# A change to a kernel

A Trainium2 kernel in Tile. Each change is traced through the code before it is run; then its result is given, and at the end why.

## The inputs

From the reference program:

~~~python
D_MODEL = 2048
BATCH = 1
SEQ = 256
DEPTH = 2
N_MIXERS = 2
N_GDN_LAYERS = (DEPTH + 1) // 2
N_DSA_LAYERS = DEPTH // 2
GDN_QK_HEADS = 16
GDN_V_HEADS = 32
GDN_DK = 128
GDN_DV = 128
GDN_CONV = 4
GDN_CHUNK = 64
GDN_QK_W = GDN_QK_HEADS * GDN_DK
GDN_V_W = GDN_V_HEADS * GDN_DV
GDN_IN_W = 2 * GDN_QK_W + 2 * GDN_V_W + 2 * GDN_V_HEADS
DSA_HEADS = 16
DSA_KV_HEADS = 4
DSA_GROUP = DSA_HEADS // DSA_KV_HEADS
DSA_DH = 128
IDX_HEADS = 16
IDX_DIM = 128
TOPK_MAX = 256
Q_BLOCK = 128
DSA_IN_W = DSA_HEADS * DSA_DH + 2 * DSA_KV_HEADS * DSA_DH + IDX_HEADS * IDX_DIM + IDX_DIM + IDX_HEADS
N_BUCKETS = 32
MAX_DISTANCE = 128
D_FF = 5120
FFN_CONV = 3
PLE_DIM = 256
DN_ALPHA = (2.0 * DEPTH) ** 0.25
DN_BETA = (8.0 * DEPTH) ** -0.25
LN_EPS = 1e-5
RMS_EPS = 1e-6
kernel_name = "hybrid_gdn_dsa_convglu_deepnorm"
~~~

The reference program's inputs, by name, type and shape:

~~~text
x: float32 [1, 256, 2048]
p: float32 [2, 1, 256, 256]
gdn_w_in: float32 [1, 2048, 12352]
gdn_conv_w: float32 [1, 4, 8192]
gdn_a_log: float32 [1, 32]
gdn_dt_bias: float32 [1, 32]
gdn_norm_g: float32 [1, 128]
gdn_w_o: float32 [1, 4096, 2048]
dsa_w_in: float32 [1, 2048, 5264]
dsa_kidx_ln_g: float32 [1, 128]
dsa_kidx_ln_b: float32 [1, 128]
dsa_w_o: float32 [1, 2048, 2048]
rel_bias: float32 [32, 16]
ln1_g: float32 [2, 2048]
ln1_b: float32 [2, 2048]
ffn_w_gate: float32 [2, 2048, 5120]
ffn_w_up: float32 [2, 2048, 5120]
ffn_conv_w: float32 [2, 3, 5120]
ffn_w_down: float32 [2, 5120, 2048]
ln2_g: float32 [2, 2048]
ln2_b: float32 [2, 2048]
ple_w_proj: float32 [2, 256, 2048]
ple_w_gate: float32 [2, 2048, 2048]
~~~

## The kernel

This version passes the check below. Parts that the changes do not touch are left out, as marked.

~~~python
import math
from contextlib import ExitStack
import numpy as np
import concourse.bass as bass
from concourse import mybir
F32 = mybir.dt.float32
F32R = mybir.dt.float32r
I32 = mybir.dt.int32
AF = mybir.ActivationFunctionType
ALU = mybir.AluOpType
PSUM = bass.MemoryType.PSUM
DRAM = bass.MemoryType.DRAM
P = 128
S = 256
D = 2048
KT = D // P
D_FF = 5120
ALPHA = 4.0 ** 0.25
LN_EPS = 1e-5
RMS_EPS = 1e-6
BIG = 3.0e38
SENT = -3.4e38
NR = 383
W_AHEAD = 1000
C_IDENT, C_TRI, C_QMIN, C_CMIN, C_CAUSAL, C_XINIT = 0, 128, 256, 384, 512, 640
B_ROWS, B_COLS, B_LEFT = 43, 12, 22
B_FROM = (0, 42, 85, P)
N_CONST = C_XINIT + B_COLS * B_ROWS
def constants():
# ... lines 30 to 44 left out
    return c, (np.arange(32)[:, None] == b[None, :]).astype(np.float32)
def bcast(ap, n, axis):
    dims = [list(x) for x in ap.ap]
    dims.insert(axis, [0, n])
    return bass.AP(tensor=ap.tensor, offset=ap.offset, ap=dims)
class Trunk:
    def __init__(self, nc, tc, ctx, t):
        self.low_last = False
        self.nc, self.tc, self.t = nc, tc, t
        pool = lambda **k: ctx.enter_context(tc.tile_pool(**k))
# ... lines 55 to 62 left out
        self.dr = pool(name="dr", bufs=2, space=DRAM)
        self.ident = self.const.tile([P, P], F32, tag="ident", name="ident")
        nc.sync.dma_start(out=self.ident, in_=t["cst"][:, C_IDENT:C_IDENT + P])
        cst = self.cst = self.cp.tile([P, C_XINIT - P], F32, tag="cst", name="cst")
# ... lines 67 to 70 left out
        self.xT = self.xtp.tile([P, KT, 2, S], F32R, tag="xT", name="xT")
        self.first, self.ready = (), {}
    def after(self, ins, to, sync=False):
        kind = mybir.DependencyClass.Sync if sync else mybir.DependencyClass.NoSync
        self.tc.add_manual_dep(ins.ins, to.ins.name, mybir.DependencyInfo(kind, mybir.DependencyReason.DATA),
                               reason="order")
    def weights(self, src, rows, nk, *cols, own=None):
# ... lines 78 to 82 left out
        raw = self.wp.tile(shape, F32, tag="raw", name="raw")
# ... lines 84 to 88 left out
        hi, lo = own or (self.hl.tile(shape, F32R, tag=k, name=k) for k in ("hi", "lo"))
        with self.tc.high_priority(offset=W_AHEAD):
# ... lines 91 to 98 left out
    def early(self, *args, own=None):
        src, rows, nk, *cols = args
        self.ready[src.tensor.name, src.offset, rows, tuple(cols)] = self.weights(*args, own=own)
    def gemm_t_steps(self, src, c0, n, x, done, kt=KT):
        nc = self.nc
        for c in range(c0, c0 + n, 256):
            w = min(256, c0 + n - c)
            nt = [(o, min(P, w - o)) for o in range(0, w, P)]
            ps = [self.mm.tile([P, 512], F32, tag="mm", name="mm_ps") for _ in nt]
            nk = 1024 // w
            for k0 in range(0, kt, nk):
# ... lines 110 to 125 left out
                if k0 + nk < kt:
                    yield
            for (o, m), q in zip(nt, ps):
                done((c - c0 + o) // P, q[:m, :])
            yield
    def gemm_steps(self, src, c0, n, x, kt, done, also=(), end=1, held=None, pin=False):
        nc = self.nc
        cols = ((c0, n), *also)
        n = sum(m for _, m in cols)
        ps = [self.mm.tile([P, 512], F32, tag="mm", name="b_ps") for _ in range(2)]
        nk = min(1 << (1024 // n).bit_length() - 1, kt)
        starts = list(range(0, kt, nk))
        for group in [[k0] for k0 in starts[:-end]] + [starts[-end:]]:
            last = group[-1] == starts[-1]
            parts = []
            for k0 in group:
                m = min(nk, kt - k0)
                hi, lo = self.weights(src, k0 * P, m, *cols)
                parts += [(k0 + k, hi[:, k, :], lo[:, k, :]) for k in range(m)]
            if last and held is not None:
                held()
            behind = self.last if last and (pin or held is not None) else None
            for halves in ((0,), (1,)) if last else (range(2),):
                for k, hi, lo in parts:
                    for a in halves:
                        xh, xl = (x(k)[:, j, a * P:(a + 1) * P] for j in range(2))
                        ins = nc.tensor.matmul(ps[a][:, :n], xh, hi, start=k == 0, stop=False)
                        if behind is not None:
                            self.after(ins, behind)
                        self.before = nc.tensor.matmul(ps[a][:, :n], xl, hi, start=False, stop=False)
                for k, hi, lo in parts:
                    for a in halves:
                        self.last = nc.tensor.matmul(ps[a][:, :n], x(k)[:, 0, a * P:(a + 1) * P], lo,
                                                     start=False, stop=k == kt - 1)
                if last:
                    done(a, ps[a][:, :n])
            yield
    def parted(self, pool, name, n):
        a = self.big.tile([P, 32, 2, S], F32R, tag="big", name=name + "A")
        b = pool.tile([P, n - 32, 2, S], F32R, tag=name + "B", name=name + "B") if n > 32 else None
        return lambda k: a[:, k] if k < 32 else b[:, k - 32]
    @staticmethod
    def go_(*steps):
        steps = list(steps)
        while steps:
            steps = [g for g in steps if next(g, steps) is not steps]
    def gemm_t(self, *args):
        self.go_(self.gemm_t_steps(*args))
    def gemm(self, *args, **how):
        self.go_(self.gemm_steps(*args, **how))
    def fold(self, pool, out, ps):
        nc = self.nc
        m = ps.shape[0]
        t = pool.tile([P, S], F32, tag="fold", name="fold", bufs=2)
        nc.scalar.activation(t[:m], ps[:, S:], AF.Copy)
        nc.vector.tensor_tensor(out, ps[:, :S], t[:m], op=ALU.add)
    def split(self, hi, lo, src):
        return (self.nc.scalar.activation(hi, src, AF.Copy),
                self.nc.vector.tensor_tensor(lo, src, hi.bitcast(F32), op=ALU.subtract))
    def to_xT(self, xT, x, a, k0, to=None):
        ps = self.sp.tile([P, 4, P], F32, tag="sp", name="t_ps")
        for k in range(4):
            self.turned = self.nc.tensor.transpose(ps[:, k], x[:, k * P:(k + 1) * P], self.ident)
            if to is not None:
                self.after(self.turned, to)
        return self.split(xT[:, k0:k0 + 4, 0, a * P:(a + 1) * P], xT[:, k0:k0 + 4, 1, a * P:(a + 1) * P], ps)
    def rows(self, pool, src, n, tag, bufs=1, start=None):
        r = pool.tile([P, n], F32, tag=tag, name=tag, bufs=bufs)
        ins = self.nc.gpsimd.dma_start(out=r, in_=bass.AP(tensor=src.tensor, offset=src.offset, ap=[[0, P], [1, n]]))
        if start is not None:
            self.after(ins, start, sync=True)
        return r
    def columns(self, pool, srcs, tag):
        nc = self.nc
        n = sum(x.shape[0] for x in srcs)
        r = pool.tile([n, P], F32, tag=tag + "_r", name=tag + "_r")
        o = 0
        for x in srcs:
            nc.gpsimd.dma_start(out=r[o:o + x.shape[0]], in_=x)
            o += x.shape[0]
        ps = self.sp.tile([P, n], F32, tag="sp", name="col_ps")
        nc.tensor.transpose(ps, r, self.ident[:n, :n])
        c = pool.tile([P, n], F32, tag=tag, name=tag)
        nc.vector.tensor_copy(c, ps)
        return c
    def residual(self, xb, ps, st):
        self.nc.vector.scalar_tensor_tensor(xb, xb, ALPHA, ps, op0=ALU.mult, op1=ALU.add)
        self.nc.vector.bn_stats(st, xb)
    def moments(self, pool, st, eps):
        nc = self.nc
        mv = pool.tile([P, 2], F32, tag="mv", name="mv", bufs=4)
        nc.vector.bn_aggr(mv, st)
        nc.vector.tensor_scalar(mv[:, 1:2], mv[:, 1:2], eps, None, op0=ALU.add)
        return mv[:, 0:1], self.rsqrt(pool, mv[:, 1:2], 1)
    def rsqrt(self, pool, z, n):
        nc = self.nc
        y = pool.tile([P, n], F32, tag=f"rs{n}", name=f"rs{n}", bufs=4)
        t = pool.tile([P, n], F32, tag=f"rt{n}", name=f"rt{n}", bufs=2)
# ... lines 224 to 232 left out
    def scale_of(self, pool, st, a):
        nc = self.nc
        mv = pool.tile([P, 2], F32, tag="lmv", name="lmv", bufs=2)
        w = pool.tile([P, 4], F32, tag="lw", name="lw", bufs=2)
# ... lines 237 to 248 left out
    def layer_norm(self, pool, g, b, gb, copies):
        nc, x, xT = self.nc, self.x, self.xT
        (_, r0, nm0), (m1, r1, _) = self.scales
        with self.tc.high_priority():
            parts, lows, pieces = [], [], []
            for k0, n in ((0, 2), (2, 2), (4, 4), (8, 4), (12, 4)):
                x0 = x[:, 0, k0 * P:(k0 + n) * P]
                pieces.append(nc.scalar.activation(x0, x0, AF.Identity, scale=r0, bias=nm0))
            for k0 in range(0, KT, 2):
                n = 2 if k0 < 4 else 0 if k0 % 4 else 4
                if n:
                    x1 = x[:, 1, k0 * P:(k0 + n) * P]
                    ins = nc.vector.tensor_scalar(x1, x1, m1, r1, op0=ALU.subtract, op1=ALU.mult)
                    if k0 >= 4:
                        self.after(pieces[k0 // 4 + 1], parts[k0 // 4 - 1])
                        self.after(ins, lows[k0 // 4 - 1])
                ps = self.sp.tile([P, 2, S], F32, tag="bk" if k0 % 4 else "sp", name="n_ps")
# ... lines 266 to 270 left out
                xb = pool.tile([P, 2, S], F32, tag="xb", name="xb", bufs=2)
                for k in range(2):
                    gk, bk = gb[:, k0 + k:k0 + k + 1], gb[:, KT + k0 + k:KT + k0 + k + 1]
                    if k0 or not k:
                        ins = nc.scalar.activation(xb[:, k], ps[:, k], AF.Identity, scale=gk, bias=bk)
                        if k0 < 4 and not k:
                            self.after(copies[k0 // 2], ins)
                    else:
                        nc.vector.tensor_scalar(xb[:, k], ps[:, k], gk, bk, op0=ALU.mult, op1=ALU.add)
                parts.append(ins)
                for k in range(2) if not k0 else (slice(0, 2),):
                    hi, lo = (xT[:, k0:k0 + 2, j][:, k] for j in range(2))
                    nc.vector.tensor_copy(hi, xb[:, k])
                    low = nc.vector.tensor_tensor(lo, xb[:, k], hi.bitcast(F32), op=ALU.subtract)
                lows.append(low)
                if k0 == 2:
                    for y, to in zip(self.split_by, (ins, low)):
                        self.after(y, to)
        def affine(pool, nb, start, bufs=1):
            cs = slice(nb * 512, (nb + 1) * 512)
            gr, br = (self.rows(pool, r[cs], 512, k, bufs, start) for r, k in ((g, "lng"), (b, "lnb")))
            def apply(halves=range(2)):
                for a in halves:
                    nc.vector.tensor_tensor(x[:, a, cs], x[:, a, cs], gr, op=ALU.mult)
                    nc.vector.tensor_tensor(x[:, a, cs], x[:, a, cs], br, op=ALU.add)
            return apply
        return affine
    def gdn_gates(self, pool, w, gk):
        nc, t = self.nc, self.t
        ab, dt, al, gr = w[:64, 0:S], w[:, 256:288], w[:, 288:320], w[:64, 320:448]
        def done(n, ps):
            with self.tc.high_priority():
                self.fold(pool, ab, ps)
# ... lines 304 to 306 left out
        ps = self.sp.tile([P, 2, 64], F32, tag="sp", name="ab_ps")
# ... lines 308 to 325 left out
        self.beta = gk.tile([P, 2, 32], F32, tag="beta", name="beta")
# ... lines 327 to 329 left out
        self.gc = gk.tile([P, 2, 32], F32, tag="gc", name="gc")
        self.ngc = gk.tile([P, 2, 32], F32, tag="ngc", name="ngc")
        self.gout = gk.tile([P, 32], F32, tag="go", name="go")
        g64 = g.rearrange("p a h -> p (a h)")
        pc = self.sp.tile([P, 256], F32, tag="sp", name="gc_ps")
        nc.tensor.matmul(pc[:, 0:64], self.tri, g64, start=True, stop=True)
        ones = pool.tile([P, P], F32, tag="y0", name="ones")
        nc.gpsimd.memset(ones, 1.0)
        nc.tensor.matmul(pc[:, 64:96], ones, g[:, 0], start=True, stop=True)
        nc.tensor.matmul(pc[:64, 128:256], g64, self.tri, start=True, stop=True)
# ... lines 340 to 343 left out
        self.grow = self.dr.tile([64, P], F32, tag="grow", name="grow", bufs=1)
        nc.gpsimd.dma_start(out=self.grow, in_=gr)
    def gdn(self, ahead):
        nc, tc, t = self.nc, self.tc, self.t
        oT = self.oT = self.big.tile([P, 32, 2, S], F32R, tag="big", name="oT")
        with tc.tile_pool(name="gk", bufs=1) as gk, tc.tile_pool(name="gw", bufs=1) as pool:
            cw = gk.tile([P, 4, 64], F32, tag="cw", name="cw")
            ng = gk.tile([P, 1], F32, tag="ng", name="ng")
            xs = [pool.tile([P, 2, 512], F32, tag=k, name="x_in", bufs=2 if k == "zs" else 1)
                  for k in ("v", "vt", "zs", "u")]
            cr = pool.tile([64, 4, P], F32, tag="y", name="cr", bufs=2)
            w = pool.tile([P, 1024], F32, tag="L", name="gates", bufs=2)
            def load(nb, to=None):
                for a in range(2):
                    nc.sync.dma_start(out=xs[nb][:, a], in_=t["x"][a * P:(a + 1) * P, nb * 512:(nb + 1) * 512])
                for a in range(2):
                    self.halves = self.to_xT(self.xT, xs[nb][:, a], a, nb * 4, to)
                later = {0: [(w[:, 256 + 32 * i:288 + 32 * i], bass.AP(tensor=t[k].tensor, offset=t[k].offset,
                                                                       ap=[[0, P], [1, 32]]))
                             for i, k in enumerate(("gdn_dt_bias", "gdn_a_log"))],
                         1: [(cr, t["gdn_conv_w"].rearrange("k (n c) -> n k c", c=P)), (self.cst, t["cst"][:, P:C_XINIT]),
                             (ng, t["gdn_norm_g"].rearrange("(p o) -> p o", o=1))]}.get(nb, ())
                for out, src in later:
                    self.after(nc.gpsimd.dma_start(out=out, in_=src), self.turned, sync=True)
            def taps(to):
                nc.gpsimd.tensor_scalar(ng, ng, 0.5, None, op0=ALU.mult)
                ps = self.sp.tile([P, 4, 64], F32, tag="sp", name="cw_ps")
                for k in range(4):
                    self.after(nc.tensor.transpose(ps[:, k], cr[:, k], self.ident[:64, :64]), to)
                nc.vector.tensor_copy(cw, ps)
            self.gdn_groups(pool, gk, cw, ng, oT, load, taps, self.gdn_gates(pool, w, gk), ahead)
    def gdn_groups(self, pool, gk, cw, ng, oT, load, taps, gates, ahead):
        nc, t = self.nc, self.t
        w_in = t["gdn_w_in"]
        pm = pool.tile([P, 8, P], F32, tag="pm", name="pm")
        nc.gpsimd.memset(pm, 0.0)
        lds = [pool.tile([P, k, n], F32, tag=f"ld{n}", name="ld")
               for k, n in ((B_ROWS, B_LEFT), (B_ROWS - B_LEFT, B_ROWS - B_LEFT))]
        for ld in lds:
            nc.gpsimd.memset(ld, 0.0)
        W = pool.tile([P, 2, 4, P], F32, tag="W", name="W")
        nc.gpsimd.memset(W, 0.0)
        pads = [pool.tile([P, 3 + S], F32, tag=f"pd{i}", name=f"pd{i}") for i in range(2)]
        for pd in pads:
            nc.gpsimd.memset(pd[:, 0:3], 0.0)
        h4 = range(4)
        five = lambda ap: ap.rearrange("p (j r) t -> p j r t", r=2)
        def conv(n0, out):
            def done(n, ps):
                pd = pads[n % 2]
                self.fold(pool, pd[:, 3:], ps)
                ac = pool.tile([P, S], F32, tag="ac", name="ac", bufs=2)
                w = cw[:, :, n0 + n]
                nc.scalar.activation(ac, pd[:, 3:], AF.Identity, scale=w[:, 3:4])
                for k in (2, 1, 0):
                    nc.vector.scalar_tensor_tensor(ac, pd[:, k:k + S], w[:, k:k + 1], ac, op0=ALU.mult, op1=ALU.add)
                o = out(n)
                nc.scalar.activation(o, ac, AF.Tanh, scale=0.5)
                nc.vector.scalar_tensor_tensor(o, o, 1.0, ac, op0=ALU.add, op1=ALU.mult)
            return done
        def decays(s):
            g = s["g"]
            dm = s["qd"] = pool.tile([P, 2, 4, P], F32, tag="qd", name="qd", bufs=2)
            nc.sync.dma_start(out=dm, in_=bass.AP(tensor=self.grow.tensor, offset=self.grow.offset + 4 * g * P,
                                                    ap=[[0, P], [32 * P, 2], [1, 4 * P]]))
            L = s["L"] = pool.tile([P, 2, 4, P], F32, tag="L", name="L", bufs=2)
            for a in range(2):
                for h in h4:
                    nc.scalar.activation(L[:, a, h], dm[:, a, h], AF.Relu, bias=self.ngc[:, a, 4 * g + h:4 * g + h + 1])
                nc.scalar.activation(L[:, a], L[:, a], AF.Exp, scale=-1.0)
        def cross(s):
            n21 = s["n21"] = pool.tile([P, 4, P], F32, tag="n21", name="n21", bufs=2)
            for h in h4:
                nc.scalar.activation(n21[:, h], s["qd"][:, 1, h], AF.Exp, bias=self.gout[:, 4 * s["g"] + h:4 * s["g"] + h + 1])
            nc.vector.tensor_tensor(five(n21), bcast(s["gram"][0][:, :, P:S], 2, 2), five(n21), op=ALU.mult)
        def causal(s):
            g, dm = s["g"], s["qd"]
            do = s["qo"] = pool.tile([P, 4, P], F32, tag="qo", name="qo")
            for h in h4:
                nc.scalar.activation(do[:, h], dm[:, 1, h], AF.Exp, bias=self.gout[:, 4 * g + h:4 * g + h + 1])
            for a in range(2):
                for h in h4:
                    gc = self.gc[:, a, 4 * g + h:4 * g + h + 1]
                    nc.vector.scalar_tensor_tensor(dm[:, a, h], dm[:, a, h], gc, self.qmin, op0=ALU.subtract, op1=ALU.min)
                nc.scalar.activation(dm[:, a], dm[:, a], AF.Exp)
            sq = s["sq"] = pool.tile([P, 2, S], F32, tag="y0", name="sq")
            nc.scalar.activation(sq, s["q"], AF.Square)
        def keys(g, rest=()):
            s = {"g": g}
            q = s["q"] = pool.tile([P, 2, S], F32, tag="q", name="q")
            k = s["k"] = pool.tile([P, 2, S], F32, tag="k", name="k")
            steps = (self.gemm_t_steps(w_in, 2048 + 256 * g, 256, self.xT, conv(16 + 2 * g, lambda n: k[:, n])),
                     self.gemm_t_steps(w_in, 256 * g, 256, self.xT, conv(2 * g, lambda n: q[:, n])))
            if not g:
                for nb in range(4):
                    load(nb, self.tail if nb else None)
                    if nb:
                        next(steps[1])
                    if nb == 3:
                        taps(self.tail)
                    self.first = self.halves
                    next(steps[0])
                next(steps[1])
                next(gates)
            for i, x in enumerate(steps):
                for j, _ in enumerate(x):
                    if i and rest:
                        rest.pop(0)()
            return s
        def gram(k, y):
            p1 = self.sp.tile([P, 2, S], F32, tag="sp", name="g1_ps")
            p2 = self.sp.tile([P, 2, P], F32, tag="sp", name="g2_ps")
            for j in range(2):
                nc.tensor.matmul(p1[:, j], k[:, j, 0:P], y[:, j], start=True, stop=True)
                nc.tensor.matmul(p2[:, j], k[:, j, P:S], y[:, j, P:S], start=True, stop=True)
            return p1, p2
        def sums(s):
            g = s["g"]
            small = lambda tag, *shape: pool.tile([P, *shape], F32, tag=tag, name=tag, bufs=2)
            ss, ik = small("ss", 4), pool.tile([P, 4], F32, tag="ik", name="ik")
            s["gram"] = gram(s["k"], s["k"])
            for a, ps in enumerate(s["gram"]):
                for h in range(2):
                    d = pool.tile([P, P], F32, tag="sqs", name="dg")
# ... lines 468 to 472 left out
            nc.vector.tensor_tensor(ik, rk, rk, op=ALU.mult)
            jar = lambda ap: bcast(ap.rearrange("p (j a) -> p a j", a=2), 2, 3)
            beta = self.beta[:, :, 4 * g:4 * g + 4].rearrange("p a (j r) -> p a j r", r=2)
            nc.vector.tensor_tensor(c, beta, jar(ik), op=ALU.mult)
# ... lines 477 to 479 left out
        def blocks(s):
            g, c, L = (s[x] for x in ("g", "c", "L"))
            p1, p2 = s["gram"]
            for a, ps in enumerate((p1, p2)):
                for h in h4:
                    nc.vector.scalar_tensor_tensor(L[:, a, h], ps[:, h // 2, 0:P], c[:, a, h // 2, h % 2:h % 2 + 1],
                                                   L[:, a, h], op0=ALU.mult, op1=ALU.mult)
            nl = B_ROWS - B_LEFT
            parts = []
            for k, n, o, tall, tag in ((B_ROWS, B_LEFT, 0, 48, "ld"), (nl, nl, B_LEFT, 32, "ldr")):
                lead = B_FROM[2] + o + tall - P
                lt = self.dr.tile([8, 3, lead + tall, n], F32, tag="lt" + tag, name="lt")
                for b, r in enumerate(B_FROM[:3]):
                    c = r + o
                    r0 = min(c, P - tall)
                    at = lead - c + r0
                    nc.sync.dma_start(out=lt[:, b, at:at + tall].rearrange("q i j -> i q j"),
                                      in_=L[r0:r0 + tall, :, :, c:c + n].rearrange("p a h j -> p (a h) j"))
                parts.append((lt, (lead + tall) * n, lead * n, k * n))
            for ld, (lt, step, at, m) in zip(lds, parts):
                for e in h4:
                    nc.sync.dma_start(out=ld[32 * e:32 * e + 24], in_=bass.AP(tensor=lt.tensor, offset=lt.offset + at,
                                                                              ap=[[step, 24], [1, m]]))
        def mixes(s):
            q, k, dm = (s[x] for x in ("q", "k", "qd"))
            p1, p2 = gram(k, q)
            for a, ps in enumerate((p1, p2)):
                nc.vector.tensor_tensor(five(dm[:, a]), bcast(ps[:, :, 0:P], 2, 2), five(dm[:, a]), op=ALU.mult)
            nc.vector.tensor_tensor(five(s["qo"]), bcast(p1[:, :, P:S], 2, 2), five(s["qo"]), op=ALU.mult)
        def squares(s):
            pss = self.sp.tile([P, 4], F32, tag="sp", name="ss_ps")
            for h in range(2):
                for a in range(2):
                    nc.tensor.matmul(pss[:, 2 * h + a:][:, 0:1], s["sq"][:, h, a * P:(a + 1) * P],
                                     self.tri[:, P - 1:P], start=True, stop=True)
            wq = s["wq"] = pool.tile([P, 2, 2], F32, tag="wq", name="wq", bufs=2)
            nc.vector.tensor_scalar(wq.rearrange("p h a -> p (h a)"), pss, 4 * RMS_EPS, RMS_EPS * 128.0,
                                    op0=ALU.add, op1=ALU.mult)
        def substitute(s):
            ld, right = lds
            xi = pool.tile([P, B_COLS, B_ROWS], F32, tag="xi", name="xi")
            nc.gpsimd.dma_start(out=xi, in_=t["cst"][:, C_XINIT:])
            for i in range(B_ROWS - 1):
                w, m = B_ROWS - 1 - i, i // 4 + 1
                col = ld[:, i + 1:, i] if i < B_LEFT else right[:, i + 1 - B_LEFT:, i - B_LEFT]
                tmp = pool.tile([P, 132], F32, tag="xt", name="xt")[:, :m * w].rearrange("p (c j) -> p c j", c=m)
                nc.gpsimd.tensor_tensor(tmp, bcast(col, m, 1), xi[:, :m, i:i + 1].to_broadcast([P, m, w]), op=ALU.mult)
                nc.gpsimd.tensor_tensor(xi[:, :m, i + 1:], xi[:, :m, i + 1:], tmp, op=ALU.subtract)
            tt = s["tt"] = self.dr.tile([32, B_COLS, 4, B_ROWS], F32, tag="tt", name="tt")
            for e in range(4):
                nc.gpsimd.dma_start(out=tt[:, :, e], in_=xi[32 * e:32 * e + 32])
        def mul(lhs, rhs, ps=None, start=None):
            ps = ps if ps is not None else self.sp.tile([P, 4, P], F32, tag="bk", name="s_ps")
            for h in h4:
                ins = nc.tensor.matmul(ps[:, h], lhs[:, h], rhs[:, h], start=True, stop=True)
                if start is not None and not h:
                    self.after(ins, start, sync=True)
            return ps
        def inverses(s):
            tt, rows = s["tt"], 4 * B_COLS
            for b, r in enumerate(B_FROM[:3]):
                r0, w = min(r, P - rows), B_FROM[b + 1] - r
                nc.gpsimd.dma_start(out=pm[r0:r0 + rows, :, r:r + w],
                                    in_=bass.AP(tensor=tt.tensor, offset=tt.offset + (b * rows - r + r0) * B_ROWS,
                                                ap=[[B_ROWS, rows], [3 * rows * B_ROWS, 8], [1, w]]))
            r1, r2 = B_FROM[1:3]
            for a in range(2):
                ps = self.sp.tile([P, 4, P - r1], F32, tag="bk", name="w_ps")
                mul(s["L"][:, a], pm[:, 4 * a:4 * a + 4, r1:], ps)
                for r, n in ((r1, r2 - r1), (r2, P - r2)):
                    nc.scalar.activation(W[:r, a, :, r:r + n], ps[:r, :, r - r1:r - r1 + n], AF.Copy)
        def begin(s):
            g = s["g"]
            v = pool.tile([P, 4, S], F32, tag="v", name="v")
            if "v" in s:
                return s["v"]
            s["v"] = self.gemm_t_steps(w_in, 4096 + 512 * g, 512, self.xT, conv(32 + 4 * g, lambda n: v[:, n])), v
            return s["v"]
        def values(s):
            g = s["g"]
            steps, v = begin(s)
            if not g:
                next(steps)
                next(gates, None)
                next(steps)
                next(steps)
                front(s)
                causal(s)
                substitute(s)
            else:
                causal(s)
                if g > 1:
                    for _ in range(3):
                        next(steps)
                mixes(s)
                next(steps)
                squares(s)
            self.go_(steps)
            vt = s["vt"] = pool.tile([P, 2, 4, P], F32, tag="vt", name="vt")
            def turn(a):
                ps = self.sp.tile([P, 4, P], F32, tag="sp", name="v_ps")
                for h in h4:
                    nc.tensor.transpose(ps[:, h], v[:, h, a * P:(a + 1) * P], self.ident)
                for h in h4:
                    nc.scalar.activation(vt[:, a, h], ps[:, h], AF.Identity, scale=s["sv"][:, a, h // 2, h % 2:h % 2 + 1])
            return [lambda: turn(0), lambda: turn(1)]
        def zgate(s, rest, behind=None):
            zs = s["zs"] = pool.tile([P, 2, 512], F32, tag="zs", name="zs", bufs=2)
            def done(a, ps):
                nc.scalar.activation(zs[:, a], ps, AF.Tanh, scale=0.5)
                nc.vector.scalar_tensor_tensor(zs[:, a], zs[:, a], 1.0, ps, op0=ALU.add, op1=ALU.mult)
            for j, _ in enumerate(self.gemm_steps(w_in, 8192 + 512 * s["g"], 512, lambda k: self.xT[:, k], KT, done)):
                if behind is not None and not j:
                    behind()
                if j > 2 and rest:
                    rest.pop(0)()
        def solve(s):
            vt = s["vt"]
            u = s["u"] = pool.tile([P, 2, 4, P], F32, tag="u", name="u")
            for a in range(2):
                rhs = vt[:, a]
                if a:
                    ps = mul(s["n21"], u[:, 0])
                    for h in h4:
                        ins = nc.vector.scalar_tensor_tensor(rhs[:, h], ps[:, h], s["nc1"][:, h:h + 1], rhs[:, h],
                                                             op0=ALU.mult, op1=ALU.add)
                y0 = pool.tile([P, 4, P], F32, tag="y0", name="y0")
                nc.scalar.activation(y0, mul(pm[:, 4 * a:4 * a + 4], rhs, start=ins if a else None), AF.Copy)
                y = y0
                for i in range(2):
                    ps = mul(W[:, a], y)
                    y = u[:, a] if i else pool.tile([P, 4, P], F32, tag="y", name="y", bufs=2)
                    nc.vector.tensor_tensor(y, y0, ps, op=ALU.subtract)
        def outputs(s):
            g, u = s["g"], s["u"]
            ss = pool.tile([P, 2, 2, 2], F32, tag="oss", name="oss", bufs=2)
            f = pool.tile([P, 2, 2, 2], F32, tag="of", name="of", bufs=2)
            parts = []
            for a in range(2):
                ps = self.sp.tile([P, 4, P], F32, tag="bk", name="o_ps")
# ... lines 620 to 623 left out
                sq = pool.tile([P, P], F32, tag="sqs", name="sqs")
                for h in h4:
                    nc.scalar.activation(sq, ps[:, h], AF.Square, accum_out=ss[:, a, h // 2, h % 2:h % 2 + 1])
                nc.vector.scalar_tensor_tensor(f[:, a], ss[:, a], 1.0 / 128, bcast(s["wq"][:, :, a], 2, 2),
                                               op0=ALU.mult, op1=ALU.add)
                parts.append(ps)
            fa = self.rsqrt(pool, f.rearrange("p a j r -> p (a j r)"), 8)
            def gate(a):
                ot = pool.tile([P, 4, P], F32, tag="y", name="ot", bufs=2)
                for h in h4:
                    ins = nc.vector.scalar_tensor_tensor(ot[:, h], parts[a][:, h], fa[:, 4 * a + h:4 * a + h + 1],
                                                         s["zs"][:, a, h * P:(h + 1) * P], op0=ALU.mult, op1=ALU.mult)
                def turn():
                    ps = self.sp.tile([P, 4, P], F32, tag="bk", name="ot_ps")
                    for h in h4:
                        t = nc.tensor.transpose(ps[:, h], ot[:, h], self.ident)
                        if not h:
                            self.after(t, ins, sync=True)
                    hi = oT[:, 4 * g:4 * g + 4, 0, a * P:(a + 1) * P]
                    lo = oT[:, 4 * g:4 * g + 4, 1, a * P:(a + 1) * P]
                    nc.scalar.activation(hi, ps, AF.Identity, scale=ng)
                    nc.vector.scalar_tensor_tensor(lo, ps, ng, hi.bitcast(F32), op0=ALU.mult, op1=ALU.subtract)
                return turn
            return [gate(a) for a in range(2)]
        def front(s):
            with self.tc.high_priority() if not s["g"] else ExitStack():
                decays(s)
                sums(s)
                blocks(s)
            cross(s)
        n, rest = keys(0), []
        for g in range(8):
            s = n
            rest += values(s)
            if not g:
                rest[:0] = [lambda: mixes(s), lambda: squares(s)]
                zgate(s, rest)
            if g < 7:
                n = keys(g + 1, rest)
                zgate(n, [], (lambda: front(n)) if g else None)
                if not g:
                    front(n)
                    for _, _ in zip(range(7), begin(n)[0]):
                        pass
            else:
                ahead(rest)
            inverses(s)
            if g < 7:
                substitute(n)
            solve(s)
            rest = outputs(s)
        for turn in rest:
            turn()
    BLOCKS = ((0, 512), (512, 512), (1024, 512), (1536, 512))
    def project_steps(self, src, h, kt, i, **how):
        c, n = self.BLOCKS[i]
        def done(a, ps):
            self.residual(self.x[:, a, c:c + n], ps, self.st[:, a, i])
            if how:
                self.scales.append(self.scale_of(self.norm, self.st, a))
        return self.gemm_steps(src, c, n, h, kt, done, **how)
    def project(self, pool, src, h, kt, g, b, prepare, lead, side=1, begun=None):
        blocks = self.BLOCKS
        self.st = pool.tile([P, 2, len(blocks), 6], F32, tag="st", name="st")
        self.norm, self.scales = pool, []
        steps = lambda i, **how: self.project_steps(src, h, kt, i, **how)
# ... lines 690 to 695 left out
        def held():
            for x in lead:
                self.early(*x)
        last = steps(len(blocks) - 1, end=2, held=held)
        for _ in range(kt // 2 - 2):
            next(last)
        with self.tc.high_priority():
            self.go_(last)
# ... lines 704 to 708 left out
    def ffn(self, i, affine):
        nc, tc, t = self.nc, self.tc, self.t
        with tc.tile_pool(name="hp", bufs=1) as hp, tc.tile_pool(name="fp", bufs=1) as pool:
            NF = D_FF // P
# ... lines 713 to 715 left out
            pads = [pool.tile([P, 2 + S], F32, tag=f"fpd{i}", name=f"fpd{i}") for i in range(2)]
            for pd in pads:
                nc.gpsimd.memset(pd[:, 0:2], 0.0)
            def gate(n, ps):
                pd = pads[n % 2]
                self.fold(pool, pd[:, 2:], ps)
                ac = gates[n] = pool.tile([P, S], F32, tag="fac", name="fac", bufs=3)
                nc.scalar.activation(ac, pd[:, 2:], AF.Identity, scale=cw[:, 2, n:n + 1])
                for k in (1, 0):
                    nc.vector.scalar_tensor_tensor(ac, pd[:, k:k + S], cw[:, k, n:n + 1], ac,
                                                   op0=ALU.mult, op1=ALU.add)
                self.mark = nc.scalar.activation(ac, ac, AF.Silu)
            def up(n, ps):
                h = pool.tile([P, S], F32, tag="fh", name="fh", bufs=2)
                self.fold(pool, h, ps)
                nc.vector.tensor_tensor(h, h, gates[n], op=ALU.mult)
                self.split(hT(n)[:, 0], hT(n)[:, 1], h)
            distances = self.distances(pool) if not i else iter(())
            for n in range(0, NF, 2):
# ... lines 735 to 741 left out
                if n % 4 == 0:
                    next(distances, None)
                if n in (6, 14, 22, 30):
                    affine(pool, n // 8, self.mark)()
            return self.project(pool, t["ffn_w_down"][i], hT, NF, t["ln2_g"][i], t["ln2_b"][i], lambda: self.fill,
                                [(t["ple_w_gate"][i], 0, 2, (c, 512)) for c in (0, 512)])
    def lead(self, i):
        return [(self.t[k][i], 0, 4, (0, 256)) for k in ("ffn_w_gate", "ffn_w_up")]
    def prepare(self, i, pool):
# ... lines 751 to 753 left out
        pw = self.pw = pool.tile([P, 2, D], F32, tag="pw", name="pw")
        pt = pw[:, 0, D - 512:].rearrange("p (a d) -> p a d", a=2)
        nc.gpsimd.dma_start(out=pt, in_=t["p"][i, 0].rearrange("(a q) d -> q a d", q=P))
        pT = pool.tile([P, 2, 2, S], F32R, tag="pT", name="pT")
        ps = self.sp.tile([P, 2, 2, P], F32, tag="sp", name="p_ps")
# ... lines 759 to 763 left out
        def fetch():
            for j in range(2):
                own = [self.xT[:, k:k + 2].rearrange("p k a s -> p k (a s)") for k in (8 + 4 * j, 10 + 4 * j)]
                self.early(t["ple_w_proj"][i], 0, 2, (left[j] * 512, 512), own=own)
        def fill():
            ins = []
            for _ in range(2):
                nb = left.pop(0)
                self.gemm(t["ple_w_proj"][i], nb * 512, 512, lambda k: pT[:, k], 2, lambda a, ps: ins.append(
                    nc.scalar.activation(pw[:, a, nb * 512:(nb + 1) * 512], ps, AF.Copy)), pin=True)
            return ins
        self.fill = fetch, fill
        return self.fill
    def ple(self, i, affine, xT=None, out=None):
        nc, tc, t, x = self.nc, self.tc, self.t, self.x
        rest = []
        def turn():
            if rest:
                rest.pop(0)()
        with tc.tile_pool(name="pp", bufs=1) as pool:
            def done(nb):
                cs = slice(nb * 512, (nb + 1) * 512)
                def f(a, ps):
                    s = pool.tile([P, 512], F32, tag="sg", name="sg", bufs=2)
                    nc.scalar.activation(s, ps, AF.Sigmoid)
                    nc.vector.tensor_tensor(s, s, self.pw[:, a, cs], op=ALU.mult)
                    nc.vector.tensor_tensor(x[:, a, cs], x[:, a, cs], s, op=ALU.add)
                    if out is not None:
                        nc.sync.dma_start(out=out[0, a * P:(a + 1) * P, cs], in_=x[:, a, cs])
                    if xT is not None:
                        rest.append(lambda: self.to_xT(xT, x[:, a, cs], a, nb * 4))
                return f
            steps = [self.gemm_steps(t["ple_w_gate"][i], nb * 512, 512, lambda k: self.xT[:, k], KT, done(nb))
                     for nb in range(4)]
            loaded = []
            load = lambda j: loaded.append(affine(pool, j, self.last, 2))
            for j in range(7):
                for a, g in enumerate(steps[:2]):
                    next(g)
                    if j in (3, 5):
                        loaded[0]((a,))
# ... lines 805 to 810 left out
            for i, g in enumerate(steps[2:]):
                for j, _ in enumerate(g):
                    if 0 < j < 7:
                        turn()
                    if not i and j in (1, 2, 4, 5):
                        loaded[0]((1 - j % 2 if j < 4 else j % 2,))
                    if not i and j in (2, 5):
                        loaded.pop(0)
                    if not i and not j:
                        load(3)
        return turn
    def distances(self, pool):
        nc, t = self.nc, self.t
        rb = pool.tile([32, 16], F32, tag="rb", name="rb")
        nc.gpsimd.dma_start(out=rb, in_=t["rel_bias"])
        oh = pool.tile([32, NR], F32, tag="xb", name="oh", bufs=2)
        nc.gpsimd.dma_start(out=oh, in_=t["onehot"])
        yield
        ps = self.sp.tile([16, NR], F32, tag="sp", name="f_ps")
        nc.tensor.matmul(ps, rb, oh, start=True, stop=True)
        fs = pool.tile([16, NR], F32, tag="xb", name="fs", bufs=2)
        nc.vector.tensor_copy(fs, ps)
        fd = self.dr.tile([16, NR], F32, tag="fd", name="fd", bufs=1)
        nc.gpsimd.dma_start(out=fd, in_=fs)
        R = 16 * NR
        fx = self.fx = self.dr.tile([P, R + 1], F32, tag="fx", name="fx", bufs=1)
        for o in range(0, R, R // 8):
            yield
            ins = nc.gpsimd.dma_start(out=fx[:, o:o + R // 8], in_=bass.AP(tensor=fd.tensor, offset=fd.offset + o,
                                                                           ap=[[0, P], [1, R // 8]]))
            self.after(ins, self.mark, sync=True)
    def dsa(self, pool, xT, oT, rest):
        nc, tc, t = self.nc, self.tc, self.t
        w_in = t["dsa_w_in"]
        span = (P, S)
        g, b = self.rows(pool, t["dsa_kidx_ln_g"], P, "kg"), self.rows(pool, t["dsa_kidx_ln_b"], P, "kb")
        wi = pool.tile([P, 2, 16], F32, tag="wi", name="wi")
        kiT = pool.tile([P, S], F32, tag="kiT", name="kiT")
        ki = pool.tile([P, 2, P + 16], F32, tag="ki", name="ki")
        v = pool.tile([P, 2, 512], F32, tag="vv", name="vv")
        NI, NV = P + 16, 184
        def keys_values(a, ps):
            nc.scalar.activation(ki[:, a], ps[:, :NI], AF.Copy)
            nc.scalar.activation(v[:, a, :NV], ps[:, NI:], AF.Copy)
        def keys():
            mv = pool.tile([P, 2, 2], F32, tag="kmv", name="kmv")
            z = pool.tile([P, 2], F32, tag="kz", name="kz")
            for a in range(2):
                st = pool.tile([P, 6], F32, tag="kst", name="kst", bufs=2)
                nc.vector.bn_stats(st, ki[:, a, :P])
                nc.vector.bn_aggr(mv[:, a], st)
            nc.vector.tensor_scalar(z, mv[:, :, 1], LN_EPS, None, op0=ALU.add)
            r = self.rsqrt(pool, z, 2)
            for a in range(2):
                y = ki[:, a, :P]
                nc.vector.scalar_tensor_tensor(y, y, mv[:, a, 0:1], g, op0=ALU.subtract, op1=ALU.mult)
                nc.vector.scalar_tensor_tensor(y, y, r[:, a:a + 1], b, op0=ALU.mult, op1=ALU.add)
            nc.vector.tensor_scalar(wi, ki[:, :, P:], 1.0 / (4.0 * math.sqrt(128.0)), None, op0=ALU.mult)
        def turn():
            pt = self.sp.tile([P, 2, P], F32, tag="sp", name="ki_ps")
            for a in range(2):
                nc.tensor.transpose(pt[:, a], ki[:, a, :P], self.ident)
            nc.vector.tensor_copy(kiT, pt.rearrange("p a s -> p (a s)"))
        sc = [pool.tile([P, span[a]], F32, tag=f"sc{a}", name=f"sc{a}") for a in range(2)]
        first, due = [], []
        def spaced(steps):
            for j, _ in enumerate(steps):
                for x in due:
                    x[0] -= 1
                while due and due[0][0] < 0:
                    due.pop(0)[1]()
        def at_once():
            while due:
                due.pop(0)[1]()
        def index(h, ps):
            qi = pool.tile([P, S], F32, tag="qi", name="qi", bufs=2)
            self.fold(pool, qi, ps)
            if h > 1:
                due.append([2, lambda: score(h, qi)])
            else:
                first.append(qi)
        def score(h, qi):
            p2 = self.sp.tile([P, 3 * P], F32, tag="sp", name="sc_ps")
            parts = (p2[:, 0:P], p2[:, P:])
            for a in range(2):
                self.after(nc.tensor.matmul(parts[a], qi[:, a * P:(a + 1) * P], kiT[:, :span[a]],
                                            start=True, stop=True), self.tail)
            rl = pool.tile([P, 3 * P], F32, tag="rl", name="rl", bufs=2)
# ... lines 899 to 904 left out
        steps = (self.gemm_steps(w_in, 5120, NI, lambda k: xT[:, k], KT, keys_values, ((2560, NV),)),
                 self.gemm_t_steps(w_in, 3072, 256, xT, index))
        next(steps[1])
        for _ in range(2):
            next(steps[0])
            rest()
        self.go_(*steps)
        fx, R = self.fx, 16 * NR
        bias = [pool.tile([P, 16, span[a]], F32, tag=f"bias{a}", name=f"bias{a}") for a in range(2)]
        def scores(n, ps):
            index(n + 2, ps)
            if n < 8:
                a, h = n // 4, n % 4 * 4
                ins = nc.gpsimd.dma_start(out=bias[a][:, h:h + 4],
                                          in_=bass.AP(tensor=fx.tensor, offset=fx.offset + 255 - P * a + NR * h,
                                                      ap=[[R, P], [NR, 4], [1, span[a]]]))
                self.after(ins, self.mark, sync=True)
        rows = self.gemm_steps(w_in, 2560 + NV, 512 - NV, lambda k: xT[:, k], KT,
# ... lines 923 to 932 left out
        for a in range(2):
            dg = sc[a][:, span[a] - P:]
            nc.vector.tensor_tensor(dg, dg, self.cmin, op=ALU.min)
            for i in range(8):
                m8 = pool.tile([P, 8], F32, tag="m8", name="m8", bufs=2)
# ... lines 938 to 944 left out
        kT = pool.tile([P, 4, S], F32, tag="kT", name="kT")
        self.gemm_t(w_in, 2048, 512, xT, lambda n, ps: self.fold(pool, kT[:, n], ps))
        def attend(h, ps):
            j = h // 4
            q = pool.tile([P, S], F32, tag="qq", name="qq", bufs=2)
            self.fold(pool, q, ps)
            lg = self.sp.tile([P, 3 * P], F32, tag="sp", name="lg_ps")
            pr = pool.tile([P, 3 * P], F32, tag="pr", name="pr", bufs=2)
            sl = (slice(0, P), slice(P, 3 * P))
            sm = pool.tile([P, 4], F32, tag="sm", name="sm", bufs=2)
# ... lines 955 to 964 left out
            pT = pool.tile([P, 3, P], F32, tag="prT", name="prT", bufs=2)
            def turn():
                tp = self.sp.tile([P, 3, P], F32, tag="bk", name="tp_ps")
                for m in range(3):
                    self.after(nc.tensor.transpose(tp[:, m], pr[:, m * P:(m + 1) * P], self.ident), self.tail)
                nc.scalar.activation(pT, tp, AF.Copy)
            def mix():
                po = self.sp.tile([P, S], F32, tag="bk", name="po_ps")
                vs = [v[:, a, j * P:(j + 1) * P] for a in range(2)]
                self.after(nc.tensor.matmul(po[:, 0:P], vs[0], pT[:, 0], start=True, stop=True), self.tail)
                nc.tensor.matmul(po[:, P:], vs[0], pT[:, 1], start=True, stop=False)
                nc.tensor.matmul(po[:, P:], vs[1], pT[:, 2], start=False, stop=True)
                self.split(oT[:, h, 0], oT[:, h, 1], po)
# ... lines 978 to 982 left out
    def run(self, out):
        nc, tc, t = self.nc, self.tc, self.t
        begun = [self.project_steps(t["gdn_w_o"], lambda k: self.oT[:, k], 32, i) for i in range(2)]
        def ahead(rest):
            for j in range(6):
                for g in begun:
                    next(g)
                    if j and rest:
                        rest.pop(0)()
        self.gdn(ahead)
        xp = tc.alloc_tile_pool(name="xp", bufs=1, side="right")
        x = self.x = xp.tile([P, 2, D], F32, tag="x", name="x")
        nc.sync.dma_start(out=x, in_=t["x"].rearrange("(a q) d -> q a d", q=P))
        pp = tc.alloc_tile_pool(name="pw0", bufs=1, side="right")
        with tc.tile_pool(name="l1", bufs=1) as pool:
# ... lines 998 to 1000 left out
        big = self.big.tile([P, 32, 2, S], F32R, tag="big", name="xT2")
        xT, aT = big[:, :16], big[:, 16:]
        rest = self.ple(0, affine, xT=xT)
        pp.release()
        with tc.tile_pool(name="da", bufs=1) as pool:
            self.dsa(pool, xT, aT, rest)
        pp = tc.alloc_tile_pool(name="pw1", bufs=1, side="right")
        with tc.tile_pool(name="l1", bufs=1) as pool:
# ... lines 1009 to 1014 left out
_SQUEEZE = ("x", "gdn_w_in", "gdn_conv_w", "gdn_a_log", "gdn_dt_bias", "gdn_norm_g", "gdn_w_o",
            "dsa_w_in", "dsa_kidx_ln_g", "dsa_kidx_ln_b", "dsa_w_o")
_KEEP = ("p", "rel_bias", "ln1_g", "ln1_b", "ln2_g", "ln2_b", "ffn_w_gate", "ffn_w_up", "ffn_conv_w",
         "ffn_w_down", "ple_w_proj", "ple_w_gate")
def kernel(**inputs):
# ... lines 1020 to 1029 left out
    for n, a in host.items():
        arrays[f"in_{n}"] = a
        t[n] = nc.dram_tensor(f"in_{n}", a.shape, mybir.dt.from_np(a.dtype), kind="ExternalInput").ap()
    out = nc.dram_tensor("out_0", (1, S, D), F32, kind="ExternalOutput").ap()
# ... lines 1034 to 1038 left out
~~~

## The check

Each version is built for the chip and then run in the instruction-level simulator with its race detector on. The run must end, and the outputs must be finite and agree with the reference within bounds. A version can fail by a data race, a semaphore race, a deadlock, NaN or inf, wrong values, a read of memory that it has not written, or a refusal by the build. The simulator fills memory that was never written with NaN and refuses most reads of bytes that still belong to an earlier tile. Tile gives a tile its slot at its first write; tiles of one tag take their slots in the order in which the code first writes them, while other ready work may be reordered; a deadlock over slots is found when the kernel is built.

## Change 1, to the kernel above

~~~diff
--- before.py
+++ after.py
@@ -377,10 +377,14 @@
         w_in = t["gdn_w_in"]
         pm = pool.tile([P, 8, P], F32, tag="pm", name="pm")
         nc.gpsimd.memset(pm, 0.0)
-        lds = [pool.tile([P, k, n], F32, tag=f"ld{n}", name="ld")
-               for k, n in ((B_ROWS, B_LEFT), (B_ROWS - B_LEFT, B_ROWS - B_LEFT))]
-        for ld in lds:
+        lds, nl = [], B_ROWS - B_LEFT
+        for k, n, o, tall in ((B_ROWS, B_LEFT, 0, 48), (nl, nl, B_LEFT, 32)):
+            lead = B_FROM[2] + o + tall - P
+            lt = self.dr.tile([32, lead + tall, n], F32, tag=f"lt{n}", name="lt", bufs=1)
+            ld = pool.tile([P, k, n], F32, tag=f"ld{n}", name="ld")
             nc.gpsimd.memset(ld, 0.0)
+            nc.gpsimd.dma_start(out=lt[24:, lead:lead + k], in_=ld[:8])
+            lds.append((lt, ld, k, n, o, tall, lead))
         W = pool.tile([P, 2, 4, P], F32, tag="W", name="W")
         nc.gpsimd.memset(W, 0.0)
         pads = [pool.tile([P, 3 + S], F32, tag=f"pd{i}", name=f"pd{i}") for i in range(2)]
@@ -418,6 +422,8 @@
             nc.vector.tensor_tensor(five(n21), bcast(s["gram"][0][:, :, P:S], 2, 2), five(n21), op=ALU.mult)
         def causal(s):
             g, dm = s["g"], s["qd"]
+            sq = s["sq"] = pool.tile([P, 2, S], F32, tag="y0", name="sq")
+            nc.scalar.activation(sq, s["q"], AF.Square)
             do = s["qo"] = pool.tile([P, 4, P], F32, tag="qo", name="qo")
             for h in h4:
                 nc.scalar.activation(do[:, h], dm[:, 1, h], AF.Exp, bias=self.gout[:, 4 * g + h:4 * g + h + 1])
@@ -426,8 +432,6 @@
                     gc = self.gc[:, a, 4 * g + h:4 * g + h + 1]
                     nc.vector.scalar_tensor_tensor(dm[:, a, h], dm[:, a, h], gc, self.qmin, op0=ALU.subtract, op1=ALU.min)
                 nc.scalar.activation(dm[:, a], dm[:, a], AF.Exp)
-            sq = s["sq"] = pool.tile([P, 2, S], F32, tag="y0", name="sq")
-            nc.scalar.activation(sq, s["q"], AF.Square)
         def keys(g, rest=()):
             s = {"g": g}
             q = s["q"] = pool.tile([P, 2, S], F32, tag="q", name="q")
@@ -484,22 +488,16 @@
                 for h in h4:
                     nc.vector.scalar_tensor_tensor(L[:, a, h], ps[:, h // 2, 0:P], c[:, a, h // 2, h % 2:h % 2 + 1],
                                                    L[:, a, h], op0=ALU.mult, op1=ALU.mult)
-            nl = B_ROWS - B_LEFT
-            parts = []
-            for k, n, o, tall, tag in ((B_ROWS, B_LEFT, 0, 48, "ld"), (nl, nl, B_LEFT, 32, "ldr")):
-                lead = B_FROM[2] + o + tall - P
-                lt = self.dr.tile([8, 3, lead + tall, n], F32, tag="lt" + tag, name="lt")
+            for lt, ld, k, n, o, tall, lead in lds:
                 for b, r in enumerate(B_FROM[:3]):
                     c = r + o
                     r0 = min(c, P - tall)
                     at = lead - c + r0
-                    nc.sync.dma_start(out=lt[:, b, at:at + tall].rearrange("q i j -> i q j"),
+                    nc.sync.dma_start(out=lt[8 * b:8 * b + 8, at:at + tall].rearrange("q i j -> i q j"),
                                       in_=L[r0:r0 + tall, :, :, c:c + n].rearrange("p a h j -> p (a h) j"))
-                parts.append((lt, (lead + tall) * n, lead * n, k * n))
-            for ld, (lt, step, at, m) in zip(lds, parts):
+            for lt, ld, k, n, o, tall, lead in lds:
                 for e in h4:
-                    nc.sync.dma_start(out=ld[32 * e:32 * e + 24], in_=bass.AP(tensor=lt.tensor, offset=lt.offset + at,
-                                                                              ap=[[step, 24], [1, m]]))
+                    nc.sync.dma_start(out=ld[32 * e:32 * e + 32], in_=lt[:, lead:lead + k])
         def mixes(s):
             q, k, dm = (s[x] for x in ("q", "k", "qd"))
             p1, p2 = gram(k, q)
@@ -516,7 +514,7 @@
             nc.vector.tensor_scalar(wq.rearrange("p h a -> p (h a)"), pss, 4 * RMS_EPS, RMS_EPS * 128.0,
                                     op0=ALU.add, op1=ALU.mult)
         def substitute(s):
-            ld, right = lds
+            ld, right = (x[1] for x in lds)
             xi = pool.tile([P, B_COLS, B_ROWS], F32, tag="xi", name="xi")
             nc.gpsimd.dma_start(out=xi, in_=t["cst"][:, C_XINIT:])
             for i in range(B_ROWS - 1):
@@ -540,8 +538,8 @@
             for b, r in enumerate(B_FROM[:3]):
                 r0, w = min(r, P - rows), B_FROM[b + 1] - r
                 nc.gpsimd.dma_start(out=pm[r0:r0 + rows, :, r:r + w],
-                                    in_=bass.AP(tensor=tt.tensor, offset=tt.offset + (b * rows - r + r0) * B_ROWS,
-                                                ap=[[B_ROWS, rows], [3 * rows * B_ROWS, 8], [1, w]]))
+                                    in_=bass.AP(tensor=tt.tensor, offset=tt.offset + (8 * b * rows - r + r0) * B_ROWS,
+                                                ap=[[B_ROWS, rows], [rows * B_ROWS, 8], [1, w]]))
             r1, r2 = B_FROM[1:3]
             for a in range(2):
                 ps = self.sp.tile([P, 4, P - r1], F32, tag="bk", name="w_ps")
@@ -571,9 +569,9 @@
                 if g > 1:
                     for _ in range(3):
                         next(steps)
+                squares(s)
+                next(steps)
                 mixes(s)
-                next(steps)
-                squares(s)
             self.go_(steps)
             vt = s["vt"] = pool.tile([P, 2, 4, P], F32, tag="vt", name="vt")
             def turn(a):
@@ -591,7 +589,7 @@
             for j, _ in enumerate(self.gemm_steps(w_in, 8192 + 512 * s["g"], 512, lambda k: self.xT[:, k], KT, done)):
                 if behind is not None and not j:
                     behind()
-                if j > 2 and rest:
+                if j > 3 and rest:
                     rest.pop(0)()
         def solve(s):
             vt = s["vt"]
@@ -656,7 +654,7 @@
             s = n
             rest += values(s)
             if not g:
-                rest[:0] = [lambda: mixes(s), lambda: squares(s)]
+                rest[:0] = [lambda: squares(s), lambda: mixes(s)]
                 zgate(s, rest)
             if g < 7:
                 n = keys(g + 1, rest)
~~~

### Trace

1. Hunks, in order.
- `lds` setup: `lt` moves out of `blocks` and becomes one persistent DRAM tile per part, `[32, lead + tall, n]`, tags `lt22` and `lt21`, `bufs=1`. A new GpSimd DMA copies `ld[:8]` (zeros) into `lt[24:, lead:lead + k]`.
- `causal`: `sq` (tag `y0`) and its `Square` move from the end to the start.
- `blocks`: writes go to `lt[8 * b:8 * b + 8]`, so the row index is 8b+q instead of 3q+b. Reads fill 32 partitions per quadrant instead of 24.
- `substitute`: unpacks `ld, right` from the tuples.
- `inverses`: the hand-built `tt` pattern takes offset `8 * b * rows` and step `rows * B_ROWS`.
- `values`: `squares`, one step, `mixes`, in place of the reverse order (PSUM tag `sp`, `wq`).
- `zgate`: `rest` pops at `j > 3` instead of `j > 2`.
- Main loop: for g=0, `squares` goes before `mixes` in `rest`.

2. Shapes of `lt`. Part one: k=43, n=22, o=0, tall=48, lead=85+0+48-128=5, so `lt` is [32, 53, 22] and the read covers rows 5:48. Part two: k=n=21, o=22, tall=32, lead=85+22+32-128=11, so `lt` is [32, 43, 21] and the read covers rows 11:32. The zero DMA pairs `lt[24:, 5:48]` [8,43,22] with `ld[:8]` [8,43,22], and [8,21,21] with [8,21,21]. Both sides are fp32, SBUF to DRAM, which a GpSimd DMA can do.

3. Is every byte read by `in_=lt[:, lead:lead + k]` written first?
- Part one: b=0 has c=0, r0=0, at=5, rows 5:53. b=1 has c=42, r0=42, at=5, rows 5:53. b=2 has c=85, r0=80, at=0, rows 0:48.
- Part two: b=0 has c=22, at=11, rows 11:43. b=1 has c=64, at=11, rows 11:43. b=2 has c=107, r0=96, at=0, rows 0:32.
- All six cover the read window for entries 0:24. Entries 24:32 come from `dma_start(out=lt[24:, lead:lead + k], in_=ld[:8])`, exactly the window read. Its source is written by `nc.gpsimd.memset(ld, 0.0)` on the line above.
- Column ranges 107:128 and 85:107 stay inside L.

4. Ordering on the persistent `lt`. The Trainium skill, DMA: Bandwidth & Descriptors, states that two DMAs on one queue are not ordered and that only the completion semaphore orders them. Every access to `lt` and `ld` is now a slice of the tile itself, so Tile tracks, among others, four kinds of edge: memset to zero DMA, zero DMA to the first read of `lt`, the zero DMA's read of `ld[:8]` to the first overwrite `ld[0:32]`, and group g's four reads to group g+1's writes. The three writes per part hit disjoint entries 0:8, 8:16, 16:24. With one tile per tag and `bufs=1`, no slot is awaited.

5. Does the permutation survive to `pm`? Partition 32e+8b+q of `ld` now holds block b of `L[:, a, h]` with q = 4a+h. `xi` is loaded from `cst[:, C_XINIT:]`; `constants` is left out. In the printed code the quadrant e selects the column group (`tt[:, :, e]`), and every entry within a quadrant runs the same recurrence. `tt` is [32, 12, 4, 43], so one entry is 48 rows of 43, matching `rows = 48`. The new address is (8b+q)·48·43 + (r0-r+i)·43 + j, which is entry 8b+q. This agrees with the write side.

6. Bounds of that read. b=0: r0=0, offset 0, w=42. b=1: r0=42, offset 384 rows, w=43. b=2: r0=80, offset 16·48-5=763 rows, w=43. The last row is 763+7·48+47=1146, under 32·48=1536. All 32 entries are written by `out=tt[:, :, e], in_=xi[32 * e:32 * e + 32]`.

7. The five lead-in rows for b=2. They land in `pm[80:85, :, 85:128]` and come from rows 43:48 of the preceding entry. That was entry 3q+1 (block 1, same q); it is now 15+q (block 1 of q=7 for q=0, block 2 of q-1 otherwise). Must these be zero? Rows 80:85 belong to block 1 and columns 85:128 to block 2, so a block-diagonal `pm` needs zeros. Row index 4c+e of 43 to 47 means (c=10, e=3) and c=11. A block has 43 rows, indices 0:43, so these columns seed no unit vector of a block. The update touches `xi[:, :m, i + 1:]` with m at most 41//4+1=11, so c=11 keeps its initial value. For (10,3), `tmp` is `col` times the column's own entries, so a zero start stays zero for finite `col`. The content is therefore independent of the block's data; the initial values are in the left-out `constants`.

8. Rows 24:32 of each quadrant of `ld` were zeros from the memset and are now zeros through `lt`. No read of `tt` reaches entry 24.

9. Is `rest` drained at g=0? `zgate` has n=512, nk=2, 8 starts, so j runs 0 to 7. `j > 3` pops four items: squares, mixes, turn(0), turn(1). `outputs` has not yet run, so `rest` holds exactly these four. It is empty before `keys(1)` allocates new `q` and `k`, and `mixes` reads the old ones in time. The later call `zgate(n, [], ...)` has nothing to pop.

10. Tag `y0`, one slot. The order of first writes is `ones`, sq(0), solve(0)'s two `y0`, sq(1), and so on, unchanged across groups. sq(g) waits for the second `y0` of solve(g-1) to be released. Its readers are `mul(W[:, a], y)` and the `tensor_tensor(y, y0, ps)` lines, all traced before `values(g)`. `squares(g)` releases `sq` before solve(g). `s["q"]` is complete when `keys` returns. On ScalarE the `Square` now precedes the `Exp` writes to `qo` and `dm`, with which it shares no bytes. Nothing it waits for is traced later, so no cycle forms.

11. Tag `sp` in PSUM. `pss` is now taken before mixes' `p1`, `p2`. `pss` is released by the `wq` instruction in the same function, and `p1`, `p2` by the three `tensor_tensor` instructions, which need `dm` and `qo` from `causal`, already traced. The gram tiles of `sums` are consumed by `blocks` and `cross` inside `front`. At most two `sp` tiles of these functions must be live together, as `gram` requires in either order. The four `pss` matmuls have `start=True, stop=True` on separate columns, so nothing accumulates. `wq` has `bufs=2`: wq(g) needs wq(g-2) released by outputs(g-2), which is traced earlier.

12. Generator counts. For g>1 `values` calls `next(steps)` 3+1 times, and for g=1 once after the seven in the main loop, the same totals as before; only `squares` and `mixes` swap around the last call. `gemm_t_steps` is partly left out. SBUF use does not grow.

13. Weighing. Coverage, bounds, index mapping, slot order and draining all close on printed lines. The riskiest new access is the 32-entry read `in_=lt[:, lead:lead + k]` from the persistent tile, closed by the zero DMA into `lt[24:, lead:lead + k]` and by tracked slices. Second is the dependence of steps 5 and 7 on the initial `xi`. The version is expected to pass.

Verdict before the run: it passes the check (chance of passing: 82 in 100).

### Result

The version passed the check. It also gave the right result on a Trainium2 chip.

## Why change 1 passed

A near version produced NaN or inf:

~~~text
NonfiniteError: lt_623 has 7568 nan elements, 25%
~~~

From that version to this one:

~~~diff
--- before.py
+++ after.py
@@ -378,8 +378,12 @@
         pm = pool.tile([P, 8, P], F32, tag="pm", name="pm")
         nc.gpsimd.memset(pm, 0.0)
-        lds = [pool.tile([P, k, n], F32, tag=f"ld{n}", name="ld")
-               for k, n in ((B_ROWS, B_LEFT), (B_ROWS - B_LEFT, B_ROWS - B_LEFT))]
-        for ld in lds:
+        lds, nl = [], B_ROWS - B_LEFT
+        for k, n, o, tall in ((B_ROWS, B_LEFT, 0, 48), (nl, nl, B_LEFT, 32)):
+            lead = B_FROM[2] + o + tall - P
+            lt = self.dr.tile([32, lead + tall, n], F32, tag=f"lt{n}", name="lt", bufs=1)
+            ld = pool.tile([P, k, n], F32, tag=f"ld{n}", name="ld")
             nc.gpsimd.memset(ld, 0.0)
+            nc.gpsimd.dma_start(out=lt[24:, lead:lead + k], in_=ld[:8])
+            lds.append((lt, ld, k, n, o, tall, lead))
         W = pool.tile([P, 2, 4, P], F32, tag="W", name="W")
         nc.gpsimd.memset(W, 0.0)
@@ -485,9 +489,5 @@
                     nc.vector.scalar_tensor_tensor(L[:, a, h], ps[:, h // 2, 0:P], c[:, a, h // 2, h % 2:h % 2 + 1],
                                                    L[:, a, h], op0=ALU.mult, op1=ALU.mult)
-            nl = B_ROWS - B_LEFT
-            parts = []
-            for k, n, o, tall, tag in ((B_ROWS, B_LEFT, 0, 48, "ld"), (nl, nl, B_LEFT, 32, "ldr")):
-                lead = B_FROM[2] + o + tall - P
-                lt = self.dr.tile([32, lead + tall, n], F32, tag="lt" + tag, name="lt")
+            for lt, ld, k, n, o, tall, lead in lds:
                 for b, r in enumerate(B_FROM[:3]):
                     c = r + o
@@ -496,9 +496,7 @@
                     nc.sync.dma_start(out=lt[8 * b:8 * b + 8, at:at + tall].rearrange("q i j -> i q j"),
                                       in_=L[r0:r0 + tall, :, :, c:c + n].rearrange("p a h j -> p (a h) j"))
-                parts.append((lt, (lead + tall) * n, lead * n, k * n))
-            for ld, (lt, step, at, m) in zip(lds, parts):
+            for lt, ld, k, n, o, tall, lead in lds:
                 for e in h4:
-                    nc.sync.dma_start(out=ld[32 * e:32 * e + 32], in_=bass.AP(tensor=lt.tensor, offset=lt.offset + at,
-                                                                              ap=[[step, 32], [1, m]]))
+                    nc.sync.dma_start(out=ld[32 * e:32 * e + 32], in_=lt[:, lead:lead + k])
         def mixes(s):
             q, k, dm = (s[x] for x in ("q", "k", "qd"))
@@ -517,5 +515,5 @@
                                     op0=ALU.add, op1=ALU.mult)
         def substitute(s):
-            ld, right = lds
+            ld, right = (x[1] for x in lds)
             xi = pool.tile([P, B_COLS, B_ROWS], F32, tag="xi", name="xi")
             nc.gpsimd.dma_start(out=xi, in_=t["cst"][:, C_XINIT:])
~~~

The riskiest access is the widened read in `blocks`, which fills `ld[32 * e:32 * e + 32]` from all 32 entries of `lt`. The writes `lt[8 * b:8 * b + 8, at:at + tall]` for b = 0, 1, 2 cover only entries 0:24. The deciding rule is the check's: memory that was never written holds NaN.

The near version allocated `lt` inside `blocks` and read it with `ap=[[step, 32], [1, m]]`, with no writer for entries 24:32. The count matches: 8 × 43 × 22 = 7568 of 32 × 946 = 30272 elements, or 25%. `lt_623` is therefore likely the first part's tile.

This version closes the gap with `nc.gpsimd.dma_start(out=lt[24:, lead:lead + k], in_=ld[:8])` after `nc.gpsimd.memset(ld, 0.0)`. That covers rows 5:48 and 11:32, the windows that are read. The zeros last through all eight groups because `lt` is allocated once, outside `blocks`, and no later write touches entries 24:32.

The kernel before the change was protected differently. It read only 24 entries into `ld[32 * e:32 * e + 24]`, and the other eight partitions of each quadrant kept their memset zeros.

The `tt` read addresses entry 8b+q, matching the write side, apart from the five lead-in rows of b = 2, which come from entry 15+q. It ends at row 1146 of 1536, inside entry 23. The near version on a chip: not run.

The trace in hindsight. Step 3 decided it, tying the read of entries 24:32 to the zero DMA that the near version lacked.

Step 4 is false in "Every access to `lt` and `ld` is now a slice of the tile itself": `substitute` reads `ld` through `bcast(col, m, 1)`, which builds a `bass.AP` by hand.

Steps 5 and 7 rested on the left-out `constants`, step 10 on `gdn_gates` for the place of `ones`, step 11 on the unprinted slot count of `sp`, and step 12 on `gemm_t_steps`. The right values in the simulator and on the chip settle the doubt over the initial `xi` and the five lead-in rows. The completed build settles the slot order of `y0` and `sp`.

To carry over. When a DMA read of a staging tile is widened past the entries that the producer loop writes, list the writer of each added entry and compare its window with the read window. If the filler is written once, check that the tile is allocated once and not per group.
